# Rework of the rotary-angle reduction, the top-k search split, and the order of weight splits and output-projection tiles

A Trainium2 kernel in raw Bass, reviewed for correctness before it was run.

## The reference

~~~python
import jax, jax.numpy as jnp
from jax import lax
import numpy as np
D_MODEL = 1024
BATCH = 1
SEQ = 512
DEPTH = 2
CHUNK = 64
HEAD_DIM = 64
ROT_DIM = HEAD_DIM // 4
ROPE_THETA = 500000.0
RMS_EPS = 1e-6
LN_EPS = 1e-6
NEG_INF = -1e30
FOX_HEADS = 8
FOX_WIDTH = FOX_HEADS * HEAD_DIM
FOX_BLOCK = 128
DSA_HEADS = 8
DSA_WIDTH = DSA_HEADS * HEAD_DIM
IDX_HEADS = 8
IDX_DIM = 64
DSA_TOPK = 256
DSA_BLOCK = 64
FOX_SPLITS = (FOX_WIDTH, FOX_WIDTH, FOX_WIDTH, FOX_HEADS, FOX_WIDTH)
DSA_SPLITS = (DSA_WIDTH, DSA_WIDTH, DSA_WIDTH, IDX_HEADS * IDX_DIM, IDX_DIM, IDX_HEADS, DSA_WIDTH)
IN0_DIM = sum(FOX_SPLITS) + sum(DSA_SPLITS)
MIX0_WIDTH = FOX_WIDTH + DSA_WIDTH
CHK_HEADS = 16
CHK_WIDTH = CHK_HEADS * HEAD_DIM
CHK_LEFT_CHUNKS = 8
MAX_REL_DIST = 128
CHK_SPLITS = (CHK_WIDTH, CHK_WIDTH, CHK_WIDTH, CHK_WIDTH)
IN1_DIM = sum(CHK_SPLITS)
kernel_name = "hybrid_fox_dsa_chunkattn_sandwich"
def rms_norm(x, g):
    xf = x.astype(jnp.float32)
    y = xf * lax.rsqrt(jnp.mean(xf * xf, axis=-1, keepdims=True) + RMS_EPS)
    return (y * g.astype(jnp.float32)).astype(x.dtype)
def layer_norm(x, g, b):
    xf = x.astype(jnp.float32)
    mu = jnp.mean(xf, axis=-1, keepdims=True)
    xc = xf - mu
    y = xc * lax.rsqrt(jnp.mean(xc * xc, axis=-1, keepdims=True) + LN_EPS)
    return (y * g.astype(jnp.float32) + b.astype(jnp.float32)).astype(x.dtype)
def take_cols(h, sizes):
    out, off = [], 0
    for n in sizes:
        out.append(h[..., off:off + n])
        off += n
    return out
def to_heads(t, n_heads):
    return t.reshape(t.shape[0], t.shape[1], n_heads, HEAD_DIM)
def rope_tables(positions):
    inv_freq = ROPE_THETA ** (-jnp.arange(0, ROT_DIM, 2, dtype=jnp.float32) / ROT_DIM)
    ang = positions.astype(jnp.float32)[..., None] * inv_freq
    return jnp.cos(ang), jnp.sin(ang)
def apply_partial_rope(t, cos, sin):
    half = ROT_DIM // 2
    c = cos[:, :, None, :].astype(t.dtype)
    s = sin[:, :, None, :].astype(t.dtype)
    t1, t2, tp = t[..., :half], t[..., half:ROT_DIM], t[..., ROT_DIM:]
    return jnp.concatenate([t1 * c - t2 * s, t2 * c + t1 * s, tp], axis=-1)
def forgetting_attention(q, k, v, f_logit):
    B, S, H, D = q.shape
    F = jnp.cumsum(jax.nn.log_sigmoid(f_logit.astype(jnp.float32)), axis=1)
    Fh = F.transpose(0, 2, 1)
    scale = D ** -0.5
    key_pos = jnp.arange(S)
    def block(i):
        start = i * FOX_BLOCK
        qb = lax.dynamic_slice_in_dim(q, start, FOX_BLOCK, axis=1)
        Fq = lax.dynamic_slice_in_dim(Fh, start, FOX_BLOCK, axis=2)
        s = jnp.einsum('bqhd,bkhd->bhqk', qb, k, preferred_element_type=jnp.float32) * scale
        s = s + Fq[..., None] - Fh[:, :, None, :]
        q_pos = start + jnp.arange(FOX_BLOCK)
        causal = key_pos[None, :] <= q_pos[:, None]
        s = jnp.where(causal[None, None], s, NEG_INF)
        p = jax.nn.softmax(s, axis=-1)
        return jnp.einsum('bhqk,bkhd->bqhd', p.astype(v.dtype), v)
    out = lax.map(block, jnp.arange(S // FOX_BLOCK))
    return out.transpose(1, 0, 2, 3, 4).reshape(B, S, H * D)
def dsa_attention(q, k, v, iq, ik, iw, top_k):
    B, S, H, D = q.shape
    scale = D ** -0.5
    idx_scale = (IDX_HEADS * IDX_DIM) ** -0.5
    key_pos = jnp.arange(S)
    def block(i):
        start = i * DSA_BLOCK
        qb = lax.dynamic_slice_in_dim(q, start, DSA_BLOCK, axis=1)
        iqb = lax.dynamic_slice_in_dim(iq, start, DSA_BLOCK, axis=1)
        iwb = lax.dynamic_slice_in_dim(iw, start, DSA_BLOCK, axis=1)
        q_pos = start + jnp.arange(DSA_BLOCK)
        limit = (q_pos // CHUNK + 1) * CHUNK
        admissible = key_pos[None, :] < limit[:, None]
        rel = jax.nn.relu(jnp.einsum('bqhd,bkd->bqhk', iqb, ik, preferred_element_type=jnp.float32))
        score = jnp.einsum('bqhk,bqh->bqk', rel, iwb.astype(jnp.float32)) * idx_scale
        score = jnp.where(admissible[None], score, NEG_INF)
        _, sel = lax.top_k(score, top_k)
        ksel = jax.vmap(lambda kb, ib: kb[ib])(k, sel)
        vsel = jax.vmap(lambda vb, ib: vb[ib])(v, sel)
        s = jnp.einsum('bqhd,bqkhd->bhqk', qb, ksel, preferred_element_type=jnp.float32) * scale
        ok = sel < limit[None, :, None]
        s = jnp.where(ok[:, None], s, NEG_INF)
        p = jax.nn.softmax(s, axis=-1)
        return jnp.einsum('bhqk,bqkhd->bqhd', p.astype(v.dtype), vsel)
    out = lax.map(block, jnp.arange(S // DSA_BLOCK))
    return out.transpose(1, 0, 2, 3, 4).reshape(B, S, H * D)
def chunk_band_attention(q, k, v, rel_table):
    B, S, H, D = q.shape
    scale = D ** -0.5
    left = CHK_LEFT_CHUNKS * CHUNK
    band = left + CHUNK
    kp = jnp.pad(k, ((0, 0), (left, 0), (0, 0), (0, 0)))
    vp = jnp.pad(v, ((0, 0), (left, 0), (0, 0), (0, 0)))
    i = jnp.arange(CHUNK)
    j = jnp.arange(band)
    dist = i[:, None] - j[None, :] + left
    bucket = jnp.clip(dist, -MAX_REL_DIST, MAX_REL_DIST) + MAX_REL_DIST
    bias = rel_table[:, bucket].astype(jnp.float32)
    def block(c):
        start = c * CHUNK
        qb = lax.dynamic_slice_in_dim(q, start, CHUNK, axis=1)
        kb = lax.dynamic_slice_in_dim(kp, start, band, axis=1)
        vb = lax.dynamic_slice_in_dim(vp, start, band, axis=1)
        s = jnp.einsum('bqhd,bkhd->bhqk', qb, kb, preferred_element_type=jnp.float32) * scale
        s = s + bias[None]
        valid = j >= left - start
        s = jnp.where(valid[None, None, None, :], s, NEG_INF)
        p = jax.nn.softmax(s, axis=-1)
        return jnp.einsum('bhqk,bkhd->bqhd', p.astype(vb.dtype), vb)
    out = lax.map(block, jnp.arange(S // CHUNK))
    return out.transpose(1, 0, 2, 3, 4).reshape(B, S, H * D)
def even_layer(x, cos, sin, pre_g, post_g, w_in, b_forget, idx_k_g, idx_k_b, w_out, top_k):
    B, S, _ = x.shape
    h = rms_norm(x, pre_g)
    proj = jnp.einsum('bsd,de->bse', h, w_in)
    fq, fk, fv, f_logit, f_gate, dq, dk, dv, iq, ik, iw, d_gate = take_cols(proj, FOX_SPLITS + DSA_SPLITS)
    fox = forgetting_attention(to_heads(fq, FOX_HEADS), to_heads(fk, FOX_HEADS),
                               to_heads(fv, FOX_HEADS), f_logit + b_forget)
    fox = fox * jax.nn.silu(f_gate)
    dq = apply_partial_rope(to_heads(dq, DSA_HEADS), cos, sin)
    dk = apply_partial_rope(to_heads(dk, DSA_HEADS), cos, sin)
    dv = to_heads(dv, DSA_HEADS)
    iq = apply_partial_rope(iq.reshape(B, S, IDX_HEADS, IDX_DIM), cos, sin)
    ik = apply_partial_rope(layer_norm(ik, idx_k_g, idx_k_b)[:, :, None, :], cos, sin)[:, :, 0, :]
    dsa = dsa_attention(dq, dk, dv, iq, ik, iw, top_k) * jax.nn.silu(d_gate)
    y = jnp.einsum('bse,ed->bsd', jnp.concatenate([fox, dsa], axis=-1), w_out)
    return x + rms_norm(y, post_g)
def odd_layer(x, pre_g, post_g, w_in, rel_table, w_out):
    h = rms_norm(x, pre_g)
    proj = jnp.einsum('bsd,de->bse', h, w_in)
    cq, ck, cv, c_gate = take_cols(proj, CHK_SPLITS)
    att = chunk_band_attention(to_heads(cq, CHK_HEADS), to_heads(ck, CHK_HEADS),
                               to_heads(cv, CHK_HEADS), rel_table)
    y = jnp.einsum('bse,ed->bsd', att * jax.nn.silu(c_gate), w_out)
    return x + rms_norm(y, post_g)
def setup_inputs(seed: int = 0) -> dict:
    key = jax.random.key(seed)
    ks = jax.random.split(key, 12)
    n_even = (DEPTH + 1) // 2
    n_odd = DEPTH // 2
    f32 = jnp.float32
    x = jax.random.normal(ks[0], (BATCH, SEQ, D_MODEL), f32)
    positions = jnp.broadcast_to(jnp.arange(SEQ, dtype=jnp.int32), (BATCH, SEQ))
    pre_norm_g = 1.0 + 0.05 * jax.random.normal(ks[1], (DEPTH, D_MODEL), f32)
    post_norm_g = 1.0 + 0.05 * jax.random.normal(ks[2], (DEPTH, D_MODEL), f32)
    w_in_even = jax.random.normal(ks[3], (n_even, D_MODEL, IN0_DIM), f32) * D_MODEL ** -0.5
    b_forget = jax.random.uniform(ks[4], (n_even, FOX_HEADS), f32, minval=1.0, maxval=5.0)
    idx_k_g = 1.0 + 0.05 * jax.random.normal(ks[5], (n_even, IDX_DIM), f32)
    idx_k_b = 0.02 * jax.random.normal(ks[6], (n_even, IDX_DIM), f32)
    w_out_even = jax.random.normal(ks[7], (n_even, MIX0_WIDTH, D_MODEL), f32) * MIX0_WIDTH ** -0.5
    w_in_odd = jax.random.normal(ks[8], (n_odd, D_MODEL, IN1_DIM), f32) * D_MODEL ** -0.5
    rel_bias = 0.5 * jax.random.normal(ks[9], (n_odd, CHK_HEADS, 2 * MAX_REL_DIST + 1), f32)
    w_out_odd = jax.random.normal(ks[10], (n_odd, CHK_WIDTH, D_MODEL), f32) * CHK_WIDTH ** -0.5
    return {"x": x, "positions": positions, "pre_norm_g": pre_norm_g, "post_norm_g": post_norm_g,
            "w_in_even": w_in_even, "b_forget": b_forget, "idx_k_g": idx_k_g, "idx_k_b": idx_k_b,
            "w_out_even": w_out_even, "w_in_odd": w_in_odd, "rel_bias": rel_bias, "w_out_odd": w_out_odd}
def reference(x, positions, pre_norm_g, post_norm_g, w_in_even, b_forget, idx_k_g, idx_k_b,
              w_out_even, w_in_odd, rel_bias, w_out_odd):
    seq = x.shape[1]
    top_k = min(DSA_TOPK, seq // 4)
    cos, sin = rope_tables(positions)
    for layer in range(DEPTH):
        if layer % 2 == 0:
            e = layer // 2
            x = even_layer(x, cos, sin, pre_norm_g[layer], post_norm_g[layer], w_in_even[e],
                           b_forget[e], idx_k_g[e], idx_k_b[e], w_out_even[e], top_k)
        else:
            o = layer // 2
            x = odd_layer(x, pre_norm_g[layer], post_norm_g[layer], w_in_odd[o], rel_bias[o], w_out_odd[o])
    return x
_drawn_inputs = setup_inputs
def setup_inputs(seed=0):
    import zlib
    import numpy as np
    out = dict(_drawn_inputs(seed))
    spreads = {}
    factors = {}
    for name, (base, spread) in spreads.items():
        noise = np.random.default_rng([zlib.crc32(name.encode()), seed]).standard_normal(out[name].shape)
        drawn = base * np.exp(spread * noise) if base else spread * noise
        out[name] = __import__('jax').numpy.asarray(drawn.astype(out[name].dtype))
    for name, factor in factors.items():
        out[name] = (out[name] * factor).astype(out[name].dtype)
    return out
~~~

## The kernel before

This version passed the check below.

Parts that the change does not touch are left out, as marked.

~~~python
from contextlib import ExitStack, contextmanager
import numpy as np
import concourse.bass as bass
from concourse import mybir
F32 = mybir.dt.float32
F32R = mybir.dt.float32r
BF16 = mybir.dt.bfloat16
I32 = mybir.dt.int32
ALU = mybir.AluOpType
ACT = mybir.ActivationFunctionType
AX = mybir.AxisListType
P = 128
D = 1024
S = 512
KT = D // P
NT = S // P
HD = 64
ROT = HD // 4
PAIRS = 8
FOX_PAIRS = 4
IDX_UNITS = 4
IDX_HEADS = 8
SMALL = 80
F_ROW, IW_ROW = 64, 72
TOPK = min(256, S // 4)
ROUNDS = TOPK // 8
CHUNK = 64
REL = 128
TAB = 2 * REL + 1
EXT = 640
THETA = 500000.0
EPS = 1e-6
NEG = -1e30
TAKEN = -3e38
BIG = 3e38
SCALE = HD ** -0.5
IDX_SCALE = (IDX_HEADS * HD) ** -0.5
OFF = [0, 128, 384, 768]
PACK = 1280
W_OFF = [None, 0, 256, 640]
W_PACK = 1152
KOFF = [0, 512, 896, 1152]
TWO_PI = 2 * np.pi
PI_HI = 6.28125
PI_MID = float(np.float32(0.0019350051879882812))
PI_LO = float(np.float32(TWO_PI - PI_HI - PI_MID))
PI_MAX = 3.1415925
ROUND_MAGIC = 12582912.0
SWAP = [i + 8 if i < 8 else i - 8 if i < 16 else i for i in range(32)]
GROUPS = [(0, [3]), (1, [3]), (0, [2]), (1, [2]), (0, [1, 0]), (1, [1, 0])]
class Steps:
# ... lines 52 to 57 left out
    def wait(self, count):
        self.eng.wait_ge(self.sem, count)
    def done(self, ins):
        self.wait(self.mark(ins))
    @contextmanager
    def loop(self, count, per_turn):
        base, n = self.base, self.n
        with self.eng.Fori(0, count) as i:
# ... lines 66 to 74 left out
def trunk_program(nc, x, positions, pre_g, post_g, w_units, w_small, b_forget, idx_g, idx_b,
                  rel_bias, rope_consts, out, neg_f_dram, ext_dram):
    with ExitStack() as ctx:
        def sb(name, shape, dt=F32):
            return ctx.enter_context(nc.sbuf_tensor(name, shape, dt))
        def sem(name):
            return ctx.enter_context(nc.semaphore(name))
        bank = [ctx.enter_context(nc.psum_tensor(f"bank{i}", [P, S], F32)) for i in range(8)]
# ... lines 83 to 233 left out
        def _(sp):
# ... lines 235 to 238 left out
            for t in range(1, NT):
                load_x(t)
            sp.dma_start(ws_raw, w_small.rearrange("p (k c) -> p k c", k=KT)).then_inc(ws_landed, 16)
            sp.dma_start(rope_c[:, :], rope_consts).then_inc(rope_landed, 16)
            sp.dma_start(pos_i, positions.partition_broadcast(P)).then_inc(rope_landed, 16)
            sp.dma_start(w_raw[:, 0, :], w_units[0]).then_inc(raw_landed[0], 16)
            for half in range(2):
# ... lines 246 to 266 left out
        def _(pool):
# ... lines 268 to 294 left out
            def normalise(g):
                for h in range(2):
                    pool.wait_ge(inv_ready, 2 * g + h + 1)
                    alone(pool)
                    for t in (3, 2, 1, 0):
                        seg = probs[:, h, OFF[t]:OFF[t] + (t + 1) * P]
                        pool.tensor_scalar(seg, seg, row_inv[:, 4 * h + t:4 * h + t + 1], 0.0,
                                           ALU.mult, ALU.add).then_inc(probs_ready, 1)
            def load_fox_bias(pair):
                src = neg_f_dram[pair].rearrange("(o n) -> o n", o=1).partition_broadcast(P)
                pool.dma_start(bias[:, :, :].rearrange("p h s -> p (h s)"), src).then_inc(bias_landed, 16)
            def load_chk_bias(pair):
                rows = ext_dram[pair].rearrange("(h n) -> h n", h=2)[:, P - 1:P - 1 + P * (EXT - 1)]
                src = rows.rearrange("h (p w) -> p h w", w=EXT - 1)[:, :, 0:S]
# ... lines 309 to 358 left out
        def _(act):
            st = Steps(act, act_steps)
            def split_hi(r, j, first=False):
                act.wait_ge(raw_landed[j], 16 * r + 16)
                if not first:
                    act.wait_ge(unit_used, 4 * r + j - 3)
                act.activation(w_hi[:, j, :], w_raw[:, j, :], ACT.Copy).then_inc(w_hi_ready, 1)
            def x_square(layer, t):
                if layer == 0:
                    act.wait_ge(x_landed[t], 16)
# ... lines 369 to 403 left out
            def q_high(a, r, rope, src=proj_bank[0]):
# ... lines 405 to 407 left out
                if rope:
                    act.wait_ge(roped, 2 * (a - 4) + 1)
                    act.activation(q_hi[:, :], rope_b[:, :], ACT.Copy).then_inc(q_hi_ready, 1)
                else:
                    act.activation(q_hi[:, :], src[:, :], ACT.Copy, scale=SCALE).then_inc(q_hi_ready, 1)
# ... lines 413 to 432 left out
            def copy_probs_t(g, h):
                wait_past(act, pv_done, 2 * g)
                for n in range(3):
                    act.wait_ge(pt_ready, 6 * g + 3 * h + n + 1)
                    a, b = (0, 512, 896, 1280)[n:n + 2]
                    act.activation(probs_t[:, h, a:b], turn_bank(g, h, n)[:, 0:b - a], ACT.Copy)\
                        .then_inc(pt_read, 1)
            def mix_high(g, pair):
                act.wait_ge(mixed, g + 1)
                act.activation(mix_hi[:, pair, :], mix[:, :], ACT.Copy).then_inc(mix_hi_ready, 1)
            def project(a, r):
                split_hi(r + 1, 0)
# ... lines 445 to 450 left out
                split_hi(r + 1, 3)
            def body(g, pair, nxt, shift=0):
                r = g + 2 + shift
                v_copy(g)
# ... lines 455 to 468 left out
                mix_high(g, pair)
            def last_body(g, pair, r):
                v_copy(g)
                for n in range(2):
# ... lines 473 to 489 left out
            act.wait_ge(ws_landed, 16)
            act.activation(ws_hi[:, :, :], ws_raw, ACT.Copy).then_inc(ws_hi_ready, 1)
            h_high(0, 1)
            h_high(0, 2)
# ... lines 494 to 502 left out
            q_high(0, 0, False)
            act.wait_ge(angle_ready, 2)
            act.activation(sin_t[:, :], rope_b[:, :], ACT.Sin).then_inc(sine_ready, 1)
            act.activation(cos_t[:, :], rope_a[:, :], ACT.Sin).then_inc(sine_ready, 1)
            def idx_high(n, hi):
                act.wait_ge(i_roped, n + 1)
                act.activation(hi, roped_buf[n % 2][:, :], ACT.Copy).then_inc(i_hi_ready, 1)
            def relu_steps(first, last):
                for s in range(first, last):
                    t = s % 3 + 1
                    act.wait_ge(idx_ready, s + 1)
# ... lines 514 to 537 left out
            split_hi(2, 3)
            body(0, 0, "fox")
            with act.Fori(1, 3) as g:
                body(g, g, "fox")
            with act.Fori(3, 7) as g:
                body(g, g, "dsa")
            last_body(7, 7, 9)
            def out_norms(layer, r, last):
                for j in (2, 3):
                    split_hi(r + 2, j)
                y_square(layer, 0)
                y_square(layer, 1)
                split_hi(r + 3, 0)
                if not last:
                    x_square(1, 0)
                split_hi(r + 3, 1)
                if not last:
                    x_square(1, 1)
                split_hi(r + 3, 2)
                split_hi(r + 3, 3)
                if not last:
                    h_high(1, 0)
                    h_high(1, 1)
                    for j in range(3):
                        split_hi(r + 4, j)
                y_square(layer, 2)
                y_square(layer, 3)
                if not last:
                    split_hi(r + 4, 3)
                    x_square(1, 2)
                    x_square(1, 3)
                    h_high(1, 2)
                    h_high(1, 3)
            out_norms(0, 9, False)
            project(8, 13)
            with act.Fori(0, 7) as i:
                body(i + 8, i, "chk", 4)
            last_body(15, 7, 21)
            out_norms(1, 21, True)
        @block.vector
        def _(dve):
            st = Steps(dve, dve_steps)
            def split_lo(r, j):
                dve.wait_ge(w_hi_ready, 4 * r + j + 1)
                dve.tensor_tensor(w_lo[:, j, :], w_raw[:, j, :], w_hi[:, j, :].bitcast(F32), ALU.subtract)\
                    .then_inc(w_lo_ready, 1)
            def x_scale(layer, t):
                dve.wait_ge(rstd_ready, NT * layer + t + 1)
                if t == 0:
                    dve.wait_ge(gpre_landed[layer], 16)
                if layer and t >= 2:
                    dve.wait_ge(xt_ready, 2 * (NT * layer + t - 1))
                dve.scalar_tensor_tensor(out=normed[layer][t], in0=xt[:, t, :], scalar=rstd[:, layer, 0, t:t + 1],
                                         in1=g_pre[:, :], op0=ALU.mult, op1=ALU.mult).then_inc(normed_ready, 1)
            def h_low(layer, t):
                for half in range(2):
                    dve.wait_ge(h_hi_ready, 2 * (NT * layer + t) + half + 1)
                    ks = slice(4 * half, 4 * half + 4)
                    dve.tensor_tensor(h_lo[:, ks, t * P:(t + 1) * P],
                                      tile_bank[t][half][:, :].rearrange("p (k s) -> p k s", k=4),
                                      h_hi[:, ks, t * P:(t + 1) * P].bitcast(F32),
                                      ALU.subtract).then_inc(h_lo_ready, 1)
            def y_scale(layer, t):
                dve.wait_ge(yrstd_ready, NT * layer + t + 1)
                if t == 0:
                    dve.wait_ge(gpost_landed, 16 * (layer + 1))
                for half in range(2):
                    cols = slice(half * S, (half + 1) * S)
                    ins = dve.scalar_tensor_tensor(out=y_normed[:, t % 2, cols], in0=tile_bank[t][half][:, :],
                                                   scalar=rstd[:, layer, 1, t:t + 1], in1=g_post[:, cols],
                                                   op0=ALU.mult, op1=ALU.mult)
                ins.then_inc(y_read, 1)
                dve.wait_ge(y_read, NT * layer + t + 1)
                dve.tensor_tensor(xt[:, t, :], xt[:, t, :], y_normed[:, t % 2, :], ALU.add).then_inc(x_added, 1)
            def rope(src, scale, dst=rope_b):
                alone(dve)
                st.done(dve.stream_shuffle(rope_a[:, :], src, SWAP))
                a = st.mark(dve.scalar_tensor_tensor(out=rope_a[:, :], in0=rope_a[:, :], scalar=scale,
                                                     in1=sin_t[:, :], op0=ALU.mult, op1=ALU.mult))
                b = st.mark(dve.scalar_tensor_tensor(out=dst[:, :], in0=src, scalar=scale, in1=cos_t[:, :],
                                                     op0=ALU.mult, op1=ALU.mult))
                st.wait(b)
                return dve.tensor_tensor(dst[:, :], dst[:, :], rope_a[:, :], ALU.add)
            def q_low(a, r, rotary, src=proj_bank[0]):
                if rotary:
# ... lines 623 to 643 left out
            def gate_make(a):
                dve.wait_ge(tanh_ready, a + 1)
                wait_past(dve, mixed, a)
                dve.scalar_tensor_tensor(out=gate, in0=tanh_g, scalar=1.0, in1=proj_bank[1][:, :],
                                         op0=ALU.add, op1=ALU.mult).then_inc(gate_ready, 1)
            def score(g, n, kind):
                h, tiles = GROUPS[n]
# ... lines 651 to 653 left out
                for t in tiles:
                    w = (t + 1) * P
                    if kind == "fox":
                        b = bias[:, h, 0:w]
                    elif kind == "chk":
# ... lines 659 to 661 left out
                    ins = dve.tensor_tensor_reduce(probs[:, h, OFF[t]:OFF[t] + w], group_bank[n][:, col:col + w],
                                                   b, -1.0, BIG, ALU.add, ALU.min,
                                                   neg_max[:, 4 * h + t:4 * h + t + 1])
                    col += w
                ins.then_inc(scored, 1)
            def inverse(g, h):
                dve.wait_ge(exp_ready, 8 * g + 6 + 2 * h)
                dve.reciprocal(row_inv[:, 4 * h:4 * h + 4], row_sum[:, 4 * h:4 * h + 4]).then_inc(inv_ready, 1)
            def search(rounds):
                for _ in range(rounds):
                    found = []
                    for t in (1, 2, 3):
                        row = work[:, W_OFF[t]:W_OFF[t] + (t + 1) * P]
                        found.append(st.mark(dve.max(best8[:, t - 1, :], row)))
                    for t in (1, 2, 3):
                        row = work[:, W_OFF[t]:W_OFF[t] + (t + 1) * P]
                        st.wait(found[t - 1])
                        alone(dve)
                        last = st.mark(dve.match_replace(row, best8[:, t - 1, :], row, TAKEN))
                    st.wait(last)
                    alone(dve)
            def mix_pair(g):
# ... lines 684 to 686 left out
                dve.scalar_tensor_tensor(out=mix[:, :], in0=pv_bank[:, :], scalar=0.5, in1=gate,
                                         op0=ALU.mult, op1=ALU.mult).then_inc(mixed, 1)
            def mix_low(g, pair):
                dve.wait_ge(mix_hi_ready, g + 1)
                dve.tensor_tensor(mix_lo[:, pair, :], mix[:, :], mix_hi[:, pair, :].bitcast(F32), ALU.subtract)\
                    .then_inc(mix_lo_ready, 1)
            def project(a, r):
                split_lo(r + 1, 0)
                q_low(a, r, False, bank[0])
                split_lo(r + 1, 1)
                k_low(a, r, False, bank[1])
                split_lo(r + 1, 2)
                gate_make(a)
                split_lo(r + 1, 3)
            def first_scores(g, kind):
                if kind == "fox":
                    dve.wait_ge(bias_landed, 16 * g + 16)
                if kind == "chk":
                    dve.wait_ge(bias_landed, 64 + 16 * (g - 8) + 16)
                wait_past(dve, pt_ready, 6 * g)
                score(g, 0, kind)
                score(g, 1, kind)
            def body(g, pair, kind, nxt, shift=0):
                r = g + 2 + shift
                first_scores(g, kind)
                for n in range(2, 6):
                    score(g, n, kind)
                split_lo(r + 1, 0)
                inverse(g, 0)
                inverse(g, 1)
                q_low(g + 1, r, nxt == "dsa")
                if nxt == "dsa":
                    k_rope(g + 1, r)
                split_lo(r + 1, 1)
                k_low(g + 1, r, nxt == "dsa")
                if kind == "fox":
                    search(2)
                split_lo(r + 1, 2)
                if kind == "fox":
                    search(2)
                split_lo(r + 1, 3)
                mix_pair(g)
                gate_make(g + 1)
                mix_low(g, pair)
            def last_body(g, pair, kind, r):
                first_scores(g, kind)
                for n in range(2, 6):
                    score(g, n, kind)
                inverse(g, 0)
                inverse(g, 1)
                for j in range(4):
                    split_lo(r + 1, j)
                split_lo(r + 2, 0)
                mix_pair(g)
                mix_low(g, pair)
                split_lo(r + 2, 1)
            def reduce_angle(target, quarter):
                st.done(dve.tensor_scalar(turns, angle, 1.0 / TWO_PI, quarter, ALU.mult, ALU.add))
                st.done(dve.tensor_scalar(turns, turns, ROUND_MAGIC, -ROUND_MAGIC, ALU.add, ALU.add))
                st.done(dve.scalar_tensor_tensor(out=target, in0=turns, scalar=-PI_HI, in1=angle,
                                                 op0=ALU.mult, op1=ALU.add))
                st.done(dve.scalar_tensor_tensor(out=target, in0=turns, scalar=-PI_MID, in1=target,
                                                 op0=ALU.mult, op1=ALU.add))
                st.done(dve.scalar_tensor_tensor(out=target, in0=turns, scalar=-PI_LO, in1=target,
                                                 op0=ALU.mult, op1=ALU.add))
                if quarter:
                    st.done(dve.tensor_scalar(target, target, TWO_PI / 4, None, ALU.add))
                dve.tensor_scalar(target, target, PI_MAX, -PI_MAX, ALU.min, ALU.max).then_inc(angle_ready, 1)
            x_scale(0, 0)
            x_scale(0, 1)
            x_scale(0, 2)
            h_low(0, 0)
            x_scale(0, 3)
            h_low(0, 1)
            dve.wait_ge(ws_hi_ready, 1)
            dve.tensor_tensor(ws_lo[:, :, :], ws_raw, ws_hi[:, :, :].bitcast(F32), ALU.subtract)\
                .then_inc(ws_lo_ready, 1)
            h_low(0, 2)
            h_low(0, 3)
            split_lo(0, 0)
            split_lo(0, 1)
            dve.wait_ge(rope_landed, 32)
            st.done(dve.tensor_copy(angle, pos_i))
            st.done(dve.tensor_scalar(angle, angle, rope_c[:, 0:1], None, ALU.mult))
            reduce_angle(rope_b[:, :], 0.0)
            rows = slice(F_ROW, F_ROW + 8)
            dve.wait_ge(consts_landed, 16 * 6)
            dve.wait_ge(small_ready, 1)
            dve.tensor_scalar(fz, small[rows, :], b_f[rows, 0:1], None, ALU.add).then_inc(fz_ready, 1)
            dve.wait_ge(angle_ready, 1)
            reduce_angle(rope_a[:, :], 0.25)
            dve.wait_ge(small_t_ready, 1)
            st.done(dve.tensor_copy(small_tok[:, :, :], bank[1][:, 0:NT * P]
                                    .rearrange("p (t c) -> p t c", t=NT)[:, :, 0:SMALL]))
            iw = small_tok[:, :, IW_ROW:IW_ROW + 8]
            st.done(dve.tensor_scalar(iw, iw, IDX_SCALE, None, ALU.mult))
            ik = small_tok[:, :, 0:HD]
            stat = [ik_stat[:, n, :] for n in range(4)]
            def spread(col):
                return ik_stat[:, col, :].rearrange("p (t o) -> p t o", o=1).to_broadcast([P, NT, HD])
            st.done(dve.tensor_reduce(stat[0], ik, AX.X, ALU.add))
            st.done(dve.tensor_scalar(stat[0], stat[0], 1.0 / HD, None, ALU.mult))
            st.done(dve.tensor_tensor(ik_c, ik, spread(0), ALU.subtract))
            st.done(dve.tensor_tensor(ik_sq, ik_c, ik_c, ALU.mult))
            st.done(dve.tensor_reduce(stat[1], ik_sq, AX.X, ALU.add))
            dve.tensor_scalar(stat[1], stat[1], 1.0 / HD, EPS, ALU.mult, ALU.add).then_inc(ik_var_ready, 1)
            q_low(0, 0, False)
            dve.wait_ge(ik_rstd_ready, 1)
            dve.tensor_tensor(ik_dup[:, :, 0, :], ik_c, spread(2), ALU.mult)
            dve.tensor_tensor(ik_dup[:, :, 1, :], ik_c, spread(2), ALU.mult).then_inc(ik_dup_ready, 1)
            split_lo(0, 2)
            dve.wait_ge(sine_ready, 2)
            dve.tensor_scalar(sin_t[:, :], sin_t[:, :], rope_c[:, 1:2], None, ALU.mult)
            st.done(dve.tensor_scalar(cos_t[:, :], cos_t[:, :], rope_c[:, 2:3], rope_c[:, 3:4], ALU.mult, ALU.add))
            def idx_rope(n, src):
                rope(src, 1.0, roped_buf[n % 2]).then_inc(i_roped, 1)
            def idx_low(n, hi, lo):
                dve.wait_ge(i_roped, n + 1)
                dve.wait_ge(i_hi_ready, n + 1)
                dve.tensor_tensor(lo, roped_buf[n % 2][:, :], hi.bitcast(F32), ALU.subtract).then_inc(i_lo_ready, 1)
            def query_rope(j):
                dve.wait_ge(unit_used, j + 3)
# ... lines 809 to 811 left out
            def query_low(j):
                idx_low(j + 1, iq_hi[:, j, :], iq_lo[:, j, :])
            def index_steps(first, last):
                for s in range(first, last):
                    t, h = s % 3 + 1, s // 3
                    w = (t + 1) * P
# ... lines 818 to 820 left out
                    if h == 0:
                        dve.tensor_scalar(row, relu[:, s % 2, 0:w], weight, None, ALU.mult).then_inc(relu_used, 1)
                    else:
                        dve.wait_ge(relu_used, s - 2)
                        dve.scalar_tensor_tensor(out=row, in0=relu[:, s % 2, 0:w], scalar=weight, in1=row,
                                                 op0=ALU.mult, op1=ALU.add).then_inc(relu_used, 1)
            dve.wait_ge(ik_t_ready, 1)
            st.done(dve.tensor_scalar(ik_gained, bank[2][:, :], ik_gb[:, 0:1], ik_gb[:, 1:2], ALU.mult, ALU.add))
            idx_rope(0, ik_gained)
            split_lo(0, 3)
            k_low(0, 0, False)
            idx_low(0, ik_hi, ik_lo)
            query_rope(0)
            split_lo(1, 0)
            query_low(0)
            index_steps(0, 6)
            split_lo(1, 1)
            query_rope(1)
            query_low(1)
            st.done(dve.memset(ones8, 1.0))
            dve.wait_ge(fl_ready, 1)
            st.done(dve.tensor_scalar(fz, fz, 0.0, None, ALU.min))
            st.done(dve.tensor_tensor(fz, fa, fz, ALU.subtract))
            dve.tensor_tensor_scan(small[rows, :], ones8, fz, 0.0, ALU.mult, ALU.add).then_inc(neg_f_ready, 1)
            dve.wait_ge(neg_f_ready, 1)
            index_steps(6, 12)
            query_rope(2)
            query_low(2)
            left = EXT - TAB
            dve.tensor_copy(ext[:, left:EXT], tab[:, ::-1])
            dve.tensor_copy(ext[:, 0:left], tab[:, TAB - 1:TAB].to_broadcast([16, left])).then_inc(ext_ready, 1)
            index_steps(12, 18)
            query_rope(3)
            query_low(3)
            index_steps(18, 24)
            dve.wait_ge(w_lo_ready, 10)
            split_lo(2, 2)
            dve.wait_ge(relu_used, 24)
            for t in (1, 2, 3):
                end = W_OFF[t] + (t + 1) * P
                last = st.mark(dve.memset(work[0:CHUNK, end - CHUNK:end], NEG))
            gate_make(0)
            split_lo(2, 3)
            st.wait(last)
            per_search = 2 * 2 * 6
            body(0, 0, "fox", "fox")
            with st.loop(2, per_search) as i:
                body(i + 1, i + 1, "fox", "fox")
            body(3, 3, "fox", "dsa")
            for t in (1, 2, 3):
                w = (t + 1) * P
                last = st.mark(dve.tensor_scalar(sel_bias[:, OFF[t]:OFF[t] + w], work[:, W_OFF[t]:W_OFF[t] + w],
                                                 TAKEN, NEG, ALU.not_equal, ALU.mult))
            st.wait(last)
            dve.wait_ge(consts_ready, 1)
            with st.loop(3, 6) as i:
                body(i + 4, i + 4, "dsa", "dsa")
            last_body(7, 7, "dsa", 9)
            def out_norms(layer, r, last):
                for j in (2, 3):
                    split_lo(r + 2, j)
                y_scale(layer, 0)
                y_scale(layer, 1)
                for j in range(4):
                    split_lo(r + 3, j)
                    if not last and j < 2:
                        x_scale(1, j)
                if not last:
                    h_low(1, 0)
                    h_low(1, 1)
                    for j in range(4):
                        split_lo(r + 4, j)
                y_scale(layer, 2)
                y_scale(layer, 3)
                if not last:
                    x_scale(1, 2)
                    x_scale(1, 3)
                    h_low(1, 2)
                    h_low(1, 3)
            out_norms(0, 9, False)
            project(8, 13)
            with st.loop(7, 0) as i:
                body(i + 8, i, "chk", "chk", 4)
            last_body(15, 7, "chk", 21)
            out_norms(1, 21, True)
        @block.tensor
        def _(pe):
            def transpose_x(layer, t):
                pe.wait_ge(normed_ready, NT * layer + t + 1)
                if layer:
                    pe.wait_ge(y_read, t + 1)
                for half in range(2):
                    for k in range(4):
                        src = normed[layer][t][:, (4 * half + k) * P:(4 * half + k + 1) * P]
                        ins = pe.transpose(tile_bank[t][half][:, k * P:(k + 1) * P], src, ident[:, :])
                    ins.then_inc(xt_ready, 1)
            def three_passes(dst, a_hi, a_lo, b_hi, b_lo, start, stop):
                pe.matmul(dst, a_hi, b_hi, start=start, stop=False)
                pe.matmul(dst, a_hi, b_lo, start=False, stop=False)
                return pe.matmul(dst, a_lo, b_hi, start=False, stop=stop)
            def unit(r, j, dst, first=0, last=S):
                pe.wait_ge(w_lo_ready, 4 * r + j + 1)
                toks = slice(first, last)
                for k in range(KT):
                    cols = slice(k * P, (k + 1) * P)
                    ins = three_passes(dst[:, toks], w_hi[:, j, cols], w_lo[:, j, cols], h_hi[:, k, toks],
                                       h_lo[:, k, toks], k == 0, k == KT - 1)
                if last == S:
                    ins.then_inc(unit_used, 1)
            def unit_q(a, r):
# ... lines 931 to 953 left out
            def scores(g, n, kind):
# ... lines 955 to 957 left out
                if n in (3, 4):
                    pe.wait_ge(scored, 6 * g + n - 2)
                rows, col = slice(HD * h, HD * h + HD), 0
                for t in tiles:
                    w = (t + 1) * P
                    dst, cols = group_bank[n], slice(t * P, (t + 1) * P)
                    ins = three_passes(dst[:, col:col + w], q_hi[rows, cols], q_lo[rows, cols],
                                       k_hi[rows, 0:w], k_lo[rows, 0:w], True, kind == "dsa")
                    if kind != "dsa":
                        mask = causal_b if kind == "fox" else chunk_b
                        ins = pe.matmul(dst[:, col + w - P:col + w], ident_b[:, :], mask[:, :], start=False, stop=True)
                    col += w
                ins.then_inc(scores_ready, 1)
            def turn_probs(g, h):
# ... lines 972 to 975 left out
                for n, keys in enumerate(([0], [1], [2, 3])):
                    if n == 2 and turn_bank(g, h, n) is score_bank[h]:
                        pe.wait_ge(scored, 6 * g + 4 + h)
                    elif n == 2:
# ... lines 980 to 987 left out
            def weigh_v(g, h):
                pe.wait_ge(pt_read, 6 * g + 3 * h + 3)
                if h == 0:
                    wait_past(pe, mixed, g)
                    pe.wait_ge(v_ready, g + 1)
                rows = slice(HD * h, HD * h + HD)
                for k in range(NT):
                    ins = pe.matmul(pv_bank[rows, k * P:S], v[:, k, rows], probs_t[:, h, KOFF[k]:KOFF[k] + S - k * P],
                                    start=(k == 0), stop=(k == NT - 1))
                ins.then_inc(pv_done, 1)
            def first_scores(g, kind):
                pe.wait_ge(k_ready, g + 1)
                pe.wait_ge(q_ready, g + 1)
                scores(g, 0, kind)
                scores(g, 1, kind)
                turn_v(g)
            def body(g, kind, nxt, shift=0):
                r = g + 2 + shift
                first_scores(g, kind)
                unit_q(g + 1, r)
                for n in range(2, 6):
                    scores(g, n, kind)
                unit_k(g + 1, r)
                turn_probs(g, 0)
                unit_v(g + 1, r, nxt == "dsa")
                weigh_v(g, 0)
                turn_probs(g, 1)
                unit_g(g + 1, r, nxt == "dsa")
                weigh_v(g, 1)
            def last_body(g, kind, layer, r):
                first_scores(g, kind)
                pe.wait_ge(gate_ready, g + 1)
                out_tile(layer, r, 0, 0)
                out_tile(layer, r, 1, 0)
                scores(g, 2, kind)
                scores(g, 3, kind)
                out_tile(layer, r, 2, 0)
                scores(g, 4, kind)
                scores(g, 5, kind)
                out_tile(layer, r, 3, 0)
                pe.wait_ge(scored, 6 * g + 5)
                out_tile(layer, r, 0, 1)
                out_tile(layer, r, 1, 1)
                turn_probs(g, 0)
                out_tile(layer, r, 2, 1)
                out_tile(layer, r, 3, 1)
                weigh_v(g, 0)
                turn_probs(g, 1)
                out_unit(layer, r + 1, 4)
                out_unit(layer, r + 1, 5)
                weigh_v(g, 1)
                out_unit(layer, r + 1, 6)
                out_unit(layer, r + 1, 7)
            def out_tile(layer, r, k, t):
                j, toks = k % 4, slice(t * P, (t + 1) * P)
                pe.wait_ge(w_lo_ready, 4 * r + j + 1)
                pe.wait_ge(mix_lo_ready, PAIRS * layer + k + 1)
                for n in range(2):
                    cols = slice(n * S, (n + 1) * S)
                    ins = three_passes(tile_bank[t][n][:, :], mix_hi[:, k, toks], mix_lo[:, k, toks],
                                       w_hi[:, j, cols], w_lo[:, j, cols], k == 0, k == KT - 1)
                if t % 2 == 1:
                    ins.then_inc(unit_used, 1)
                elif k == KT - 1:
                    ins.then_inc(y_ready, 1)
            def out_unit(layer, r, k):
                half = (r - (9, 21)[layer]) // 2
                out_tile(layer, r, k, 2 * half)
                out_tile(layer, r, k, 2 * half + 1)
            def second_half(layer, r):
                pe.wait_ge(pt_read, 48 * (layer + 1))
                pe.wait_ge(mixed, 8 * (layer + 1))
                for k in range(KT):
                    out_unit(layer, r + k // 4, k)
                    if layer == 0 and k in (4, 5):
                        transpose_x(1, k - 4)
            pe.wait_ge(consts_ready, 1)
            for t in range(NT):
                transpose_x(0, t)
            pe.wait_ge(ws_lo_ready, 1)
            for half in range(2):
                pe.wait_ge(h_lo_ready, NT * (half + 1))
                toks = slice(half * S // 2, (half + 1) * S // 2)
                for k in range(KT):
                    ins = three_passes(bank[0][0:SMALL, toks], ws_hi[:, k, :], ws_lo[:, k, :], h_hi[:, k, toks],
                                       h_lo[:, k, toks], k == 0, k == KT - 1)
            ins.then_inc(small_done, 1)
            unit(0, 0, proj_bank[0])
            pe.wait_ge(small_ready, 1)
            for t in range(NT):
                ins = pe.transpose(bank[1][:, t * P:t * P + SMALL], small[:, t * P:(t + 1) * P],
                                   ident[0:SMALL, 0:SMALL])
            ins.then_inc(small_t_ready, 1)
            unit(0, 1, proj_bank[1])
            pe.wait_ge(ik_dup_ready, 1)
            for t in range(NT):
                ins = pe.transpose(bank[2][:, t * P:(t + 1) * P], ik_dup[:, t, :, :].rearrange("p c d -> p (c d)"),
# ... lines 1085 to 1090 left out
            def index_scores(j):
                pe.wait_ge(i_lo_ready, j + 2)
                for s in range(6 * j, 6 * j + 6):
                    t, h = s % 3 + 1, s // 3
                    if s >= 3:
                        pe.wait_ge(relu_ready, s - 2)
                    rows, w, cols = slice(HD * (h % 2), HD * (h % 2) + HD), (t + 1) * P, slice(t * P, (t + 1) * P)
                    three_passes(score_bank[s % 3][:, 0:w], iq_hi[rows, j, cols], iq_lo[rows, j, cols],
                                 ik_hi[rows, 0:w], ik_lo[rows, 0:w], True, True).then_inc(idx_ready, 1)
            index_scores(0)
# ... lines 1101 to 1111 left out
            pe.wait_ge(relu_ready, 24)
            body(0, "fox", "fox")
            with pe.Fori(1, 3) as g:
                body(g, "fox", "fox")
            body(3, "fox", "dsa")
            with pe.Fori(4, 7) as g:
                body(g, "dsa", "dsa")
            last_body(7, "dsa", 0, 9)
            second_half(0, 11)
            pe.wait_ge(h_lo_ready, 3 * NT)
# ... lines 1122 to 1132 left out
            second_half(1, 23)
def unit_columns(w, first, width, pair):
    cols = w[:, first + pair * P:first + pair * P + P]
    return cols.reshape(KT, P, P).transpose(1, 0, 2).reshape(P, KT * P)
def kernel(x, positions, pre_norm_g, post_norm_g, w_in_even, b_forget, idx_k_g, idx_k_b,
# ... lines 1138 to 1173 left out
    args = [nc.dram_tensor(n, a.shape, mybir.dt.from_np(a.dtype), kind="ExternalInput").ap()
            for n, a in arrays.items()]
    out = nc.dram_tensor("out", (S, D), F32, kind="ExternalOutput").ap()
    neg_f_dram = nc.dram_tensor("neg_f", (4, 2 * S), F32, kind="Internal").ap()
    ext_dram = nc.dram_tensor("ext", (PAIRS, 2 * P * EXT), F32, kind="Internal").ap()
# ... lines 1179 to 1182 left out
~~~

## The change

The change shortens the vector engine's work. The sine argument is range-reduced once, and the cosine argument is derived from it as a quarter turn minus its absolute value. The sixteen top-k rounds move to 5, 5, 5 and 1 over the four fox pairs, and the last weight split of each pair goes behind the mix so that the mix is released sooner. The output projection is cut into half tiles, so that its first matmuls need not wait for the gate. The second half finishes tile 2 before tile 3, so that norms, squares and splits overlap with matmuls.

~~~diff
--- before.py
+++ after.py
@@ -557,15 +557,17 @@
                 split_hi(r + 3, 3)
                 if not last:
                     h_high(1, 0)
                     h_high(1, 1)
-                    for j in range(3):
-                        split_hi(r + 4, j)
                 y_square(layer, 2)
+                if not last:
+                    split_hi(r + 4, 0)
+                    split_hi(r + 4, 1)
+                    split_hi(r + 4, 2)
                 y_square(layer, 3)
                 if not last:
+                    x_square(1, 2)
                     split_hi(r + 4, 3)
-                    x_square(1, 2)
                     x_square(1, 3)
                     h_high(1, 2)
                     h_high(1, 3)
             out_norms(0, 9, False)
@@ -705,9 +707,9 @@
                     dve.wait_ge(bias_landed, 64 + 16 * (g - 8) + 16)
                 wait_past(dve, pt_ready, 6 * g)
                 score(g, 0, kind)
                 score(g, 1, kind)
-            def body(g, pair, kind, nxt, shift=0):
+            def body(g, pair, kind, nxt, shift=0, rounds=(0, 0)):
                 r = g + 2 + shift
                 first_scores(g, kind)
                 for n in range(2, 6):
                     score(g, n, kind)
@@ -718,17 +720,15 @@
                 if nxt == "dsa":
                     k_rope(g + 1, r)
                 split_lo(r + 1, 1)
                 k_low(g + 1, r, nxt == "dsa")
-                if kind == "fox":
-                    search(2)
+                search(rounds[0])
                 split_lo(r + 1, 2)
-                if kind == "fox":
-                    search(2)
-                split_lo(r + 1, 3)
+                search(rounds[1])
                 mix_pair(g)
                 gate_make(g + 1)
                 mix_low(g, pair)
+                split_lo(r + 1, 3)
             def last_body(g, pair, kind, r):
                 first_scores(g, kind)
                 for n in range(2, 6):
                     score(g, n, kind)
@@ -739,43 +739,25 @@
                 split_lo(r + 2, 0)
                 mix_pair(g)
                 mix_low(g, pair)
                 split_lo(r + 2, 1)
-            def reduce_angle(target, quarter):
-                st.done(dve.tensor_scalar(turns, angle, 1.0 / TWO_PI, quarter, ALU.mult, ALU.add))
-                st.done(dve.tensor_scalar(turns, turns, ROUND_MAGIC, -ROUND_MAGIC, ALU.add, ALU.add))
-                st.done(dve.scalar_tensor_tensor(out=target, in0=turns, scalar=-PI_HI, in1=angle,
+            sine_angle, cosine_angle = rope_b[:, :], rope_a[:, :]
+            st.done(dve.tensor_scalar(turns, angle, 1.0 / TWO_PI, ROUND_MAGIC, ALU.mult, ALU.add))
+            st.done(dve.tensor_scalar(turns, turns, -ROUND_MAGIC, None, ALU.add))
+            st.done(dve.scalar_tensor_tensor(out=sine_angle, in0=turns, scalar=-PI_HI, in1=angle,
+                                             op0=ALU.mult, op1=ALU.add))
+            for part in (PI_MID, PI_LO):
+                st.done(dve.scalar_tensor_tensor(out=sine_angle, in0=turns, scalar=-part, in1=sine_angle,
                                                  op0=ALU.mult, op1=ALU.add))
-                st.done(dve.scalar_tensor_tensor(out=target, in0=turns, scalar=-PI_MID, in1=target,
-                                                 op0=ALU.mult, op1=ALU.add))
-                st.done(dve.scalar_tensor_tensor(out=target, in0=turns, scalar=-PI_LO, in1=target,
-                                                 op0=ALU.mult, op1=ALU.add))
-                if quarter:
-                    st.done(dve.tensor_scalar(target, target, TWO_PI / 4, None, ALU.add))
-                dve.tensor_scalar(target, target, PI_MAX, -PI_MAX, ALU.min, ALU.max).then_inc(angle_ready, 1)
-            x_scale(0, 0)
-            x_scale(0, 1)
-            x_scale(0, 2)
-            h_low(0, 0)
-            x_scale(0, 3)
-            h_low(0, 1)
-            dve.wait_ge(ws_hi_ready, 1)
-            dve.tensor_tensor(ws_lo[:, :, :], ws_raw, ws_hi[:, :, :].bitcast(F32), ALU.subtract)\
-                .then_inc(ws_lo_ready, 1)
-            h_low(0, 2)
-            h_low(0, 3)
-            split_lo(0, 0)
-            split_lo(0, 1)
-            dve.wait_ge(rope_landed, 32)
-            st.done(dve.tensor_copy(angle, pos_i))
-            st.done(dve.tensor_scalar(angle, angle, rope_c[:, 0:1], None, ALU.mult))
-            reduce_angle(rope_b[:, :], 0.0)
+            dve.tensor_scalar(sine_angle, sine_angle, PI_MAX, -PI_MAX, ALU.min, ALU.max).then_inc(angle_ready, 1)
+            dve.wait_ge(angle_ready, 1)
+            st.done(dve.scalar_tensor_tensor(out=cosine_angle, in0=sine_angle, scalar=-1.0, in1=sine_angle,
+                                             op0=ALU.mult, op1=ALU.min))
+            dve.tensor_scalar(cosine_angle, cosine_angle, TWO_PI / 4, None, ALU.add).then_inc(angle_ready, 1)
             rows = slice(F_ROW, F_ROW + 8)
             dve.wait_ge(consts_landed, 16 * 6)
             dve.wait_ge(small_ready, 1)
             dve.tensor_scalar(fz, small[rows, :], b_f[rows, 0:1], None, ALU.add).then_inc(fz_ready, 1)
-            dve.wait_ge(angle_ready, 1)
-            reduce_angle(rope_a[:, :], 0.25)
             dve.wait_ge(small_t_ready, 1)
             st.done(dve.tensor_copy(small_tok[:, :, :], bank[1][:, 0:NT * P]
                                     .rearrange("p (t c) -> p t c", t=NT)[:, :, 0:SMALL]))
             iw = small_tok[:, :, IW_ROW:IW_ROW + 8]
@@ -861,13 +843,14 @@
                 last = st.mark(dve.memset(work[0:CHUNK, end - CHUNK:end], NEG))
             gate_make(0)
             split_lo(2, 3)
             st.wait(last)
-            per_search = 2 * 2 * 6
-            body(0, 0, "fox", "fox")
-            with st.loop(2, per_search) as i:
-                body(i + 1, i + 1, "fox", "fox")
-            body(3, 3, "fox", "dsa")
+            rounds = (3, 2)
+            assert 3 * sum(rounds) + 1 == ROUNDS
+            body(0, 0, "fox", "fox", rounds=rounds)
+            with st.loop(2, 6 * sum(rounds)) as i:
+                body(i + 1, i + 1, "fox", "fox", rounds=rounds)
+            body(3, 3, "fox", "dsa", rounds=(1, 0))
             for t in (1, 2, 3):
                 w = (t + 1) * P
                 last = st.mark(dve.tensor_scalar(sel_bias[:, OFF[t]:OFF[t] + w], work[:, W_OFF[t]:W_OFF[t] + w],
                                                  TAKEN, NEG, ALU.not_equal, ALU.mult))
@@ -887,14 +870,16 @@
                         x_scale(1, j)
                 if not last:
                     h_low(1, 0)
                     h_low(1, 1)
-                    for j in range(4):
+                y_scale(layer, 2)
+                if not last:
+                    for j in range(3):
                         split_lo(r + 4, j)
-                y_scale(layer, 2)
                 y_scale(layer, 3)
                 if not last:
                     x_scale(1, 2)
+                    split_lo(r + 4, 3)
                     x_scale(1, 3)
                     h_low(1, 2)
                     h_low(1, 3)
             out_norms(0, 9, False)
@@ -1015,11 +1000,13 @@
                 unit_g(g + 1, r, nxt == "dsa")
                 weigh_v(g, 1)
             def last_body(g, kind, layer, r):
                 first_scores(g, kind)
+                out_part(layer, r, 0, 0, 0)
+                out_part(layer, r, 1, 0, 0)
                 pe.wait_ge(gate_ready, g + 1)
-                out_tile(layer, r, 0, 0)
-                out_tile(layer, r, 1, 0)
+                out_part(layer, r, 0, 0, 1)
+                out_part(layer, r, 1, 0, 1)
                 scores(g, 2, kind)
                 scores(g, 3, kind)
                 out_tile(layer, r, 2, 0)
                 scores(g, 4, kind)
@@ -1037,16 +1024,17 @@
                 out_unit(layer, r + 1, 5)
                 weigh_v(g, 1)
                 out_unit(layer, r + 1, 6)
                 out_unit(layer, r + 1, 7)
-            def out_tile(layer, r, k, t):
-                j, toks = k % 4, slice(t * P, (t + 1) * P)
+            def out_part(layer, r, k, t, n):
+                j, toks, cols = k % 4, slice(t * P, (t + 1) * P), slice(n * S, (n + 1) * S)
                 pe.wait_ge(w_lo_ready, 4 * r + j + 1)
                 pe.wait_ge(mix_lo_ready, PAIRS * layer + k + 1)
-                for n in range(2):
-                    cols = slice(n * S, (n + 1) * S)
-                    ins = three_passes(tile_bank[t][n][:, :], mix_hi[:, k, toks], mix_lo[:, k, toks],
-                                       w_hi[:, j, cols], w_lo[:, j, cols], k == 0, k == KT - 1)
+                return three_passes(tile_bank[t][n][:, :], mix_hi[:, k, toks], mix_lo[:, k, toks],
+                                    w_hi[:, j, cols], w_lo[:, j, cols], k == 0, k == KT - 1)
+            def out_tile(layer, r, k, t):
+                out_part(layer, r, k, t, 0)
+                ins = out_part(layer, r, k, t, 1)
                 if t % 2 == 1:
                     ins.then_inc(unit_used, 1)
                 elif k == KT - 1:
                     ins.then_inc(y_ready, 1)
@@ -1056,12 +1044,16 @@
                 out_tile(layer, r, k, 2 * half + 1)
             def second_half(layer, r):
                 pe.wait_ge(pt_read, 48 * (layer + 1))
                 pe.wait_ge(mixed, 8 * (layer + 1))
-                for k in range(KT):
-                    out_unit(layer, r + k // 4, k)
-                    if layer == 0 and k in (4, 5):
-                        transpose_x(1, k - 4)
+                for k in range(4):
+                    out_unit(layer, r, k)
+                for k in range(4, KT):
+                    out_tile(layer, r + 1, k, 2)
+                    if layer == 0 and k in (5, 6):
+                        transpose_x(1, k - 5)
+                for k in range(4, KT):
+                    out_tile(layer, r + 1, k, 3)
             pe.wait_ge(consts_ready, 1)
             for t in range(NT):
                 transpose_x(0, t)
             pe.wait_ge(ws_lo_ready, 1)
~~~

## The check

The check is the build for the chip, then a run in the instruction-level simulator with its race detector on. The run must end, and the outputs must be finite and agree with the reference within bounds. The ways it can end:

A. it passes
B. a data race: two accesses to the same memory (SBUF, PSUM or DRAM) that nothing orders, a PSUM bank conflict among them
C. a semaphore race: a wait that different increments can meet, or an increment or clear that is not ordered with a wait and can change what the wait sees
D. deadlock or hang: instructions wait on each other for ever, whether the build finds the cycle, the simulator stops, or the run times out
E. NaN or inf turns up in an output or on the way
F. wrong values: finite, but they differ from the reference by more than the check allows
G. a read of memory that was never written or still holds another tile's data, or an access out of bounds
H. the build refuses the kernel: no space, an operand or instruction that the hardware rules do not allow, or a check of the builder such as low-precision accumulation
I. the chip stops the program with an error

## The review, before the run

**Start of the vector program (least trusted).** The diff replaces `reduce_angle` and everything between that helper and its first call. The old text held `x_scale(0, 0)` to `x_scale(0, 3)`, `h_low(0, 0)` to `h_low(0, 3)`, the `ws_lo` subtraction, `split_lo(0, 0)` and `split_lo(0, 1)`. It also held `dve.wait_ge(rope_landed, 32)`, `dve.tensor_copy(angle, pos_i)` and the multiply by `rope_c[:, 0:1]`. None of these comes back. The hunk's 25 new lines are 12 added and 13 context, and the later hunk offsets leave no room for an insertion elsewhere.

**`angle`.** Its only visible writers were the two deleted lines. After the definitions, the first vector instruction is `dve.tensor_scalar(turns, angle, 1.0 / TWO_PI, ROUND_MAGIC, ...)`. It runs at the start, before any wait for a DMA, and reads bytes that nothing has filled. The simulator fills such bytes with NaN. The NaN passes into `turns`, `rope_b` and `rope_a`.

**`normed_ready`.** Only `x_scale` increments it, and only the layer 1 calls remain, in `out_norms`. PE's first `transpose_x(0, 0)` waits for `normed_ready` to reach 1 with the count at 0. PE therefore never produces `xt_ready`, and later never reaches `small_done`. DVE stops at `dve.wait_ge(small_ready, 1)`, so it never reaches `x_scale(1, 0)`.

`ws_lo_ready`, the layer 0 `h_lo_ready` increments and the first two `w_lo_ready` increments have also lost their producers. The program cannot end even if the NaN is tolerated. The bad read comes earlier in time than the stall, so the first report depends on whether the simulator stops at that read.

**`rope_c`.** With the `rope_landed` wait gone, no wait on that DMA's own semaphore stands before the later reads of columns 1 to 3. Those reads lie behind the stall.

**Angle mathematics, taken alone.** `min(-s, s)` is `-|s|`. Adding a quarter turn gives an argument whose sine is cos(s), within plus or minus pi/2. `angle_ready` still receives two increments, and the wait for 1 protects the read of `sine_angle`. This is sound if `angle` holds data.

**Search.** Three bodies of 3+2 rounds plus one round make 16, which equals `ROUNDS`. One round makes six marks, so `6 * sum(rounds)` = 30 per trip matches `st.loop`. `search(0)` emits nothing. Safe.

**`split_lo(r + 1, 3)` after `mix_low`.** PE's gate unit in body g uses round r = g+2, which was split earlier. Only the next body needs round r+1. The delayed split does not hold back `weigh_v(g, 1)`, so no cycle arises.

**Output projection.** `out_part` keeps the same operands and start/stop flags. The early half tile writes `tile_bank[0][0]` before `gate_ready`. The gate reads `proj_bank[1]`, so this is safe only if the two are different banks. The bank table is not shown.

**`second_half`.** Tile 2 for k = 4 to 7 ends with the `y_ready` increment, and tile 3 then gives four `unit_used` increments. `split_hi(13, 0)` waits for 49, which is 48 plus the first tile 3 unit. ACT runs `y_square(layer, 2)` before that, in the order in which PE produces. The moved `x_square(1, 2)` follows `y_scale(layer, 2)` on DVE. No cycle found.

**Verdict.** The unwritten `angle` comes first, and the missing `normed_ready` producers make a hang certain if the run gets that far. The choice is between G, E for the same NaN reported as a value, and D.

Chances: A 1%, B 4%, C 1%, D 32%, E 19%, F 1%, G 40%, H 1%, I 1%.

Forecast: G

## The result

The version read memory that it had not written, or went out of bounds.

~~~text
RuntimeError: Attempt to read data for sbuf tensor cos_t (id: 31) accessed memory that's uninitialized
~~~

## The repair

A later version passed the same check. Against the failing version:

~~~diff
--- before.py
+++ after.py
@@ -734,18 +734,34 @@
                     score(g, n, kind)
                 inverse(g, 0)
                 inverse(g, 1)
                 for j in range(4):
                     split_lo(r + 1, j)
                 split_lo(r + 2, 0)
                 mix_pair(g)
                 mix_low(g, pair)
                 split_lo(r + 2, 1)
+            x_scale(0, 0)
+            x_scale(0, 1)
+            x_scale(0, 2)
+            h_low(0, 0)
+            x_scale(0, 3)
+            h_low(0, 1)
+            dve.wait_ge(ws_hi_ready, 1)
+            dve.tensor_tensor(ws_lo[:, :, :], ws_raw, ws_hi[:, :, :].bitcast(F32), ALU.subtract)\
+                .then_inc(ws_lo_ready, 1)
+            h_low(0, 2)
+            h_low(0, 3)
+            split_lo(0, 0)
+            split_lo(0, 1)
+            dve.wait_ge(rope_landed, 32)
+            st.done(dve.tensor_copy(angle, pos_i))
+            st.done(dve.tensor_scalar(angle, angle, rope_c[:, 0:1], None, ALU.mult))
             sine_angle, cosine_angle = rope_b[:, :], rope_a[:, :]
             st.done(dve.tensor_scalar(turns, angle, 1.0 / TWO_PI, ROUND_MAGIC, ALU.mult, ALU.add))
             st.done(dve.tensor_scalar(turns, turns, -ROUND_MAGIC, None, ALU.add))
             st.done(dve.scalar_tensor_tensor(out=sine_angle, in0=turns, scalar=-PI_HI, in1=angle,
                                              op0=ALU.mult, op1=ALU.add))
             for part in (PI_MID, PI_LO):
                 st.done(dve.scalar_tensor_tensor(out=sine_angle, in0=turns, scalar=-part, in1=sine_angle,
                                                  op0=ALU.mult, op1=ALU.add))
             dve.tensor_scalar(sine_angle, sine_angle, PI_MAX, -PI_MAX, ALU.min, ALU.max).then_inc(angle_ready, 1)
~~~

## Why

**The fault.** The change replaced `reduce_angle` and derived the cosine argument from the sine argument. The hunk also deleted the whole stretch between the helper's definition and its first call, and put nothing back. Three of the lost lines wait for the DMAs and fill `angle`:

`dve.wait_ge(rope_landed, 32)`
`st.done(dve.tensor_copy(angle, pos_i))`
`st.done(dve.tensor_scalar(angle, angle, rope_c[:, 0:1], None, ALU.mult))`

The new code still reads it: `st.done(dve.tensor_scalar(turns, angle, 1.0 / TWO_PI, ROUND_MAGIC, ALU.mult, ALU.add))`. In code order this follows the helper definitions directly. It is the first vector instruction visible in that program, and no wait stands before it.

**How the message comes about.** The tool names `cos_t`, not `angle`. `angle` is used as a bare name, as `turns`, `pos_i` and `ws_raw` are, which suits a view of another tensor. Its definition is not printed.

The inference is that `angle` is a view of `cos_t`. The direct uses of `cos_t` support this:

- ACT writes it with `act.activation(cos_t[:, :], rope_a[:, :], ACT.Sin)` after `act.wait_ge(angle_ready, 2)`.
- DVE's first direct read, the `tensor_scalar` on `cos_t`, stands after `dve.wait_ge(sine_ready, 2)`, so it comes after that write.
- That read also stands after `dve.wait_ge(small_t_ready, 1)`, which this version cannot pass, as shown below.

A read through `angle` at the start fits the message. `turns` is written before it is read.

**What lay behind it.** The deleted `x_scale(0, 0)` to `x_scale(0, 3)` were the layer 0 producers of `normed_ready`. On PE, `transpose_x(0, t)` waits for that semaphore near the start, and `.then_inc(small_t_ready, 1)` comes later in PE's program. On DVE, `dve.wait_ge(small_t_ready, 1)` comes before the layer 1 `x_scale` calls in `out_norms`, the remaining visible producers.

PE therefore waits for DVE's later `x_scale`, and DVE cannot get past its wait for PE's later increment. This stall is read from the code. The run stopped before showing it.

**The repair.** It puts the sixteen deleted lines back ahead of the angle arithmetic.

- The three lines above remove the reported error. They write `angle` from `pos_i` and `rope_c` after both DMAs have landed, and `st.done` orders each write before the next step. This is a cure: the buffer now holds the angles.
- The `x_scale`, `h_low`, `ws_lo` and `split_lo` lines have no part in this message. They restore the producers of `normed_ready`, `h_lo_ready`, `ws_lo_ready` and the first two `w_lo_ready` counts. Restoring only the three `angle` lines should leave the stall (not run).

The repair touches nothing else. The single reduction with `-|s|` plus a quarter turn, the 3+2 search rounds, the moved splits, `out_part` and the new `second_half` all stand unaltered in the version that passed. None of them needed repair to pass this check.

**Not settled.** The definitions of `angle` and `turns` are not printed, so the alias with `cos_t` is inferred. No run shows which fault would follow the read.

## On a chip

It would do harm: if the read goes through, the angle steps would work on whatever SBUF held, and the program would then stall because PE's wait on `normed_ready` and DVE's wait on `small_t_ready` cannot both be met. The stall rests on the code and on the Trainium skill's page "Debugging Trainium Hangs", which lists unsatisfiable semaphore waits as a cause of hangs. Nothing shown says what the chip does with the read itself.

## The review in hindsight

The review named the cause and the right letter. The deciding step was to treat the deleted block as a list of producers and look for each one in the new text: "None of these comes back." It backed this with the hunk's line counts, then found the first reader: "It runs at the start, before any wait for a DMA, and reads bytes that nothing has filled."

Ranking the read before the stall was also right. The read stands first on DVE with no wait before it.

One statement did not match the run: "The NaN passes into `turns`, `rope_b` and `rope_a`." The simulator stopped at the read itself, so no NaN travelled. The review had left that open by saying that the first report "depends on whether the simulator stops at that read".

## What to carry to other kernels

When a change replaces a helper and its calls, list every statement that the hunk deletes around them, and find for each buffer written and each semaphore incremented there a surviving producer. Then find the first reader of each orphaned buffer and the first wait on each orphaned semaphore: within one engine's program, the earliest in program order is the likely first report. A tool message may name another tensor than the code line does, so compare it with bare names that may be views of that tensor.
